# A change to a kernel

A Trainium2 kernel in raw Bass for eight cores. Each change is traced through the code before it is run; then its result is given, and at the end why.

## The inputs

From the reference program:

~~~python
D_MODEL = 1024
BATCH = 1
SEQ = 1024
DEPTH = 1
FOURIER_GROUPS = 8
FOURIER_GROUP_DIM = 128
FOURIER_WIDTH = FOURIER_GROUPS * FOURIER_GROUP_DIM
ATTN_HEAD_DIM = 64
N_HEADS = D_MODEL // (2 * ATTN_HEAD_DIM)
QK_WIDTH = N_HEADS * 2 * ATTN_HEAD_DIM
V_WIDTH = N_HEADS * 2 * ATTN_HEAD_DIM
IN_WIDTH = FOURIER_WIDTH + 2 * QK_WIDTH + V_WIDTH
N_BRANCHES = 2
D_FF = ((-(-8 * D_MODEL // 3) + 255) // 256) * 256
PLE_DIM = 256
Q_BLOCK = 128
RMS_EPS = 1e-6
kernel_name = "hybrid_fnet_diffattn_encoder_block"
_drawn_inputs = setup_inputs
def setup_inputs(seed: int = 0) -> dict:
    key = jax.random.key(seed)
    ks = jax.random.split(key, 24)
    f32 = jnp.float32
    def w(k, shape, fan_in):
        return jax.random.normal(k, shape, f32) * (fan_in ** -0.5)
    def gain(k, shape):
        return 1.0 + 0.02 * jax.random.normal(k, shape, f32)
    L = DEPTH
    return {
        "x": jax.random.normal(ks[0], (BATCH, SEQ, D_MODEL), f32),
        "p": jax.random.normal(ks[1], (DEPTH, BATCH, SEQ, PLE_DIM), f32),
        "g_mix": gain(ks[2], (L, D_MODEL)),
        "w_in": w(ks[3], (L, D_MODEL, IN_WIDTH), D_MODEL),
        "lambda_q1": 0.1 * jax.random.normal(ks[4], (L, ATTN_HEAD_DIM), f32),
        "lambda_k1": 0.1 * jax.random.normal(ks[5], (L, ATTN_HEAD_DIM), f32),
        "lambda_q2": 0.1 * jax.random.normal(ks[6], (L, ATTN_HEAD_DIM), f32),
        "lambda_k2": 0.1 * jax.random.normal(ks[7], (L, ATTN_HEAD_DIM), f32),
        "g_subln": gain(ks[8], (L, 2 * ATTN_HEAD_DIM)),
        "w_fourier_out": w(ks[9], (L, FOURIER_WIDTH, D_MODEL), FOURIER_WIDTH),
        "w_attn_out": w(ks[10], (L, V_WIDTH, D_MODEL), V_WIDTH),
        "w_branch_gate": w(ks[11], (L, D_MODEL, N_BRANCHES * D_MODEL), D_MODEL),
        "b_branch_gate": 0.02 * jax.random.normal(ks[12], (L, N_BRANCHES * D_MODEL), f32),
        "w_o": w(ks[13], (L, D_MODEL, D_MODEL), D_MODEL),
        "g_ffn": gain(ks[14], (L, D_MODEL)),
        "w_ffn_gate": w(ks[15], (L, D_MODEL, D_FF), D_MODEL),
        "w_ffn_up": w(ks[16], (L, D_MODEL, D_FF), D_MODEL),
        "w_ffn_down": w(ks[17], (L, D_FF, D_MODEL), D_FF),
        "g_ple": gain(ks[18], (L, D_MODEL)),
        "w_ple_gate": w(ks[19], (L, D_MODEL, D_MODEL), D_MODEL),
        "w_ple_proj": w(ks[20], (L, PLE_DIM, D_MODEL), PLE_DIM),
        "g_final": gain(ks[21], (D_MODEL,)),
    }
def setup_inputs(seed=0):
    import zlib
    import numpy as np
    out = dict(_drawn_inputs(seed))
    spreads = {}
    factors = {'g_mix': 3.477,
     'lambda_k1': 4.497,
     'lambda_q2': 4.742,
     'g_subln': 6.993,
     'b_branch_gate': 8.0,
     'g_ffn': 4.655,
     'g_ple': 8.0,
     'g_final': 2.75}
    for name, (base, spread) in spreads.items():
        noise = np.random.default_rng([zlib.crc32(name.encode()), seed]).standard_normal(out[name].shape)
        drawn = base * np.exp(spread * noise) if base else spread * noise
        out[name] = __import__('jax').numpy.asarray(drawn.astype(out[name].dtype))
    for name, factor in factors.items():
        out[name] = (out[name] * factor).astype(out[name].dtype)
    return out
~~~

## The kernel

This version passes the check below. Parts that the changes do not touch are left out, as marked.

~~~python
from contextlib import ExitStack
import concourse.bass as bass
from concourse import mybir
F32 = mybir.dt.float32
F32R = mybir.dt.float32r
ALU = mybir.AluOpType
ACT = mybir.ActivationFunctionType
CORES = 8
P = 128
SEQ = 1024
D = 1024
KT = D // P
TT = SEQ // P
HALF = 512
MIRROR = P // 2
GROUPS = 8
HEADS = 8
HD = 64
PAIRS = HEADS // 2
D_FF = 2816
PLE = 256
EPS = 1e-6
LAMBDA_INIT = 0.8 - 0.6
NJ = -(-D_FF // HALF)
FF_WIDTH = [min(HALF, D_FF - HALF * j) for j in range(NJ)]
CHUNK = 1024
RAW_SLOTS = 10
HI_SLOTS = 6
POOL_EVERY = 5
SCORE_SLOTS = 2
MORE_SLOTS = 6
def column_chunks(name, c0, width=HALF):
    per = CHUNK // width
    return [(name, per * q, per, c0, width) for q in range(KT // per)]
def row_chunks(name, first, count):
    return [(name, r, 1, 0, D) for r in range(first, first + count)]
def parts(kind):
    return 4 if kind in "VAO" else 2
def step_weights(s):
    kind, c = s[:2]
# ... lines 41 to 51 left out
    elif kind in ("FG", "FU"):
        chunks = column_chunks({"FG": "w_ffn_gate", "FU": "w_ffn_up"}[kind], HALF * c, FF_WIDTH[c])
    elif kind in COLUMNS:
# ... lines 55 to 60 left out
COLUMNS = {"Q": ("w_in", D), "U": ("w_in", 0), "G": ("w_branch_gate", 0), "F": ("w_fourier_out", 0),
           "A": ("w_attn_out", 0), "O": ("w_o", 0), "PG": ("w_ple_gate", 0)}
BESIDE_NORM = (("K", 0, 0), ("K", 1, 0))
ORDER = {
# ... lines 65 to 72 left out
ORDER = {engine: [(step[:-1], int(step[-1])) for step in steps.split()] for engine, steps in ORDER.items()}
XS_SLOTS = 3
X_IN_CHUNK = (6, 7, 8, 9)
def schedule():
    def unit(kind, c):
        return [(kind, c, n) for n in range(parts(kind))]
# ... lines 79 to 101 left out
SCHEDULE = schedule()
STREAM = []
FIRST, COUNT = {}, {}
for _s in list(BESIDE_NORM) + SCHEDULE:
    FIRST[_s], COUNT[_s] = len(STREAM), len(step_weights(_s))
    STREAM += step_weights(_s)
N_CHUNKS = len(STREAM)
MERGES = {("A", 0, 3): 0, ("A", 1, 3): 1}
MAKES_CHUNKS = {_s: _after[0][-1] != "T" and _after[0] not in ("CH", "OS", "ON")
                and _after not in MERGES and _second not in MERGES
                for _s, _after, _second in zip(SCHEDULE, SCHEDULE[1:] + [("end",)], SCHEDULE[2:] + [("end",)] * 2)}
WIDER = FIRST["V", PAIRS - 1, 0] + RAW_SLOTS
TURN = {}
for _s in list(BESIDE_NORM) + SCHEDULE:
    if _s[0] in "KV":
        TURN[_s] = len(TURN)
    elif _s[0] in "QUGFO" and _s[2] == 0:
        TURN[_s[:2]] = len(TURN)
GATES = {("G", 1, 0): 0, ("F", 0, 0): 1, ("A", 1, 1): 2, ("G", 3, 1): 3}
T_AT = {s: n for n, s in enumerate(s for s in SCHEDULE if s[0] == "T")}
K_AT = {s: n for n, s in enumerate(s for s in TURN if s[0] == "K")}
ST_AT = {s: n for n, s in enumerate(s for s in SCHEDULE if s[0] in ("oT", "mT", "x1T", "pT", "gT", "x2T"))}
ST_BANK = {"oT": (2, 3), "mT": (2, 3), "x1T": (0, 1), "pT": (4,), "gT": (6, 7) * 3, "x2T": (6, 7)}
def used_up():
    done, count = {}, 0
    for s in list(BESIDE_NORM) + SCHEDULE:
        if s[0] in "KV" or s[:2] == ("D", NJ - 1):
            count += COUNT[(*s[:2], 0)] if s[2] == (3 if s[0] == "V" else 1) else 0
        else:
            count += COUNT[s]
        done[s] = count
    return done
USED = used_up()
def slot(j):
    if j < WIDER:
        return (j - WIDER) % RAW_SLOTS
    return (j - WIDER + RAW_SLOTS) % (RAW_SLOTS + MORE_SLOTS)
def slot_loads(j):
    return sum(slot(i) == slot(j) for i in range(j + 1))
def on_pool(j):
    return j < len(BESIDE_NORM) or FIRST["Q", 0, 0] <= j < FIRST["PP", 0, 0] and j % POOL_EVERY == POOL_EVERY - 1
def lo_count(j, pool):
    return sum(on_pool(i) == pool for i in range(j + 1))
def tiles(ap):
    return ap.rearrange("p (f c) -> p f c", c=P)
def encoder_layer(nc, x, p, stream, g_mix, lambda_q1, lambda_k1, lambda_q2, lambda_k2, g_subln,
                  b_branch_gate, g_ffn, g_ple, g_final, ident_in, chan_in, pos_in, mask_in,
                  distance_in, q_scale_in, out):
    ctx = ExitStack()
    with ctx:
        arena_bytes = 212736
        ctx.enter_context(nc.sbuf_tensor("arena", [P, arena_bytes // 4], F32))
        base = 16512
        def place(name, at, shape, dt=F32):
            size = 4
            for n in shape[1:]:
                size *= n
            assert at % 32 == 0 and at + size <= arena_bytes, (name, at, size)
            return nc.alloc_sbuf_tensor_at(name, shape, dt, offset=base + at)
        def sem(name):
            return ctx.enter_context(nc.semaphore(name))
        K = 1024
        h_hi = place("h_hi", 0, [P, TT, KT, P], F32R)
        h_lo = place("h_lo", 32 * K, [P, TT, KT, P], F32R)
        HI, RAW = 64 * K, (64 + 4 * HI_SLOTS) * K
        w_hi_buf = [place(f"w_hi{r}", HI + 4 * K * r, [P, CHUNK], F32R) for r in range(HI_SLOTS)]
        raw_at = [RAW + 4 * K * r for r in range(RAW_SLOTS)] + [n * K for n in (184, 188, 8, 12, 16, 20)]
        w_raw = [place(f"w_raw{r}", at, [P, CHUNK]) for r, at in enumerate(raw_at)]
        w_lo_buf = [place(f"w_lo{r}", at, [P, CHUNK], F32R) for r, at in enumerate(raw_at)]
# ... lines 171 to 218 left out
        def column(name, n):
            used[0] += 32 * (-(-n // 8))
            return place(name, used[0] - 32 * (-(-n // 8)), [P, n])
# ... lines 222 to 227 left out
        r_mean, r_rstd = column("r_mean", 4), column("r_rstd", 4)
        r_sum, shifted = column("r_sum", 1), column("shifted", TT + HEADS + 3)
        neg_half, eps_col = column("neg_half", 1), column("eps_col", 1)
        x_own = place("x_own", 128 * K, [P, D])
        gain_ffn = place("gain_ffn", 132 * K, [P, D])
        gain_ple = place("gain_ple", 136 * K, [P, D])
        gain_final = place("gain_final", 140 * K, [P, D])
        p_raw = place("p_raw", 180 * K, [P, PLE])
        pt_hi = place("pt_hi", 181 * K, [P, PLE // P, P], F32R)
        pt_lo = place("pt_lo", 182 * K, [P, PLE // P, P], F32R)
        xg = place("xg", 4 * K, [P, D])
        silu = [place(f"silu{r}", (24 + 2 * r) * K, [P, HALF]) for r in range(2)]
        gu = [place(f"gu{r}", (28 + 2 * r) * K, [P, HALF]) for r in range(2)]
        gt_hi = [place(f"gt_hi{r}", (36 + 2 * r) * K, [P, 4, P], F32R) for r in range(2)]
        gt_lo = [place(f"gt_lo{r}", (40 + 2 * r) * K, [P, 4, P], F32R) for r in range(2)]
        ot_hi = place("ot_hi", 36 * K, [P, KT, P], F32R)
        ot_lo = place("ot_lo", 40 * K, [P, KT, P], F32R)
        mt_hi = place("mt_hi", 24 * K, [P, KT, P], F32R)
        mt_lo = place("mt_lo", 28 * K, [P, KT, P], F32R)
        x1t_hi = place("x1t_hi", 44 * K, [P, KT, P], F32R)
        x1t_lo = place("x1t_lo", 48 * K, [P, KT, P], F32R)
        gated_a = place("gated_a", 52 * K, [P, D])
        merged = place("merged", 56 * K, [P, D])
        x1 = place("x1", 60 * K, [P, D])
        x2 = place("x2", 148 * K, [P, D])
        x2t_hi = place("x2t_hi", 152 * K, [P, KT, P], F32R)
        x2t_lo = place("x2t_lo", 156 * K, [P, KT, P], F32R)
        ple = place("ple", 160 * K, [P, D])
        x3 = place("x3", 164 * K, [P, D])
        junk = place("junk", 168 * K, [P, D])
        x3g = place("x3g", 172 * K, [P, D])
        y = place("y", 176 * K, [P, D])
        banks = ctx.enter_context(nc.psum_tensor("banks", [P, 8, HALF], F32))
        def bank(i, lo=0, hi=HALF):
            return banks[:, i, lo:hi]
        def half(n):
            return slice(n * HALF, (n + 1) * HALF)
# ... lines 265 to 270 left out
        raw_in = [sem(f"raw_in{r}") for r in range(RAW_SLOTS + MORE_SLOTS)]
        w_hi, w_lo_dve, w_lo_pool, chunk_done = sem("w_hi"), sem("w_lo_dve"), sem("w_lo_pool"), sem("chunk_done")
# ... lines 273 to 279 left out
        q_tp, q_his, q_los = sem("q_tp"), sem("q_his"), sem("q_los")
        lam_dots, lam_exped, lam_ready, sub_ready = sem("lam_dots"), sem("lam_exped"), sem("lam_ready"), sem("sub_ready")
        score_done, biased, max_ready, exped = sem("score_done"), sem("biased"), sem("max_ready"), sem("exped")
        inv_done, coef_done, diff_done = sem("inv_done"), sem("coef_done"), sem("diff_done")
        t_done, t_his, t_los = sem("t_done"), sem("t_his"), sem("t_los")
        pv_done, o_parted, o_summed = sem("pv_done"), sem("o_parted"), sem("o_summed")
        o_sq, o_inv, o_done = sem("o_sq"), sem("o_inv"), sem("o_done")
        at_done, at_hid, at_lod = sem("at_done"), sem("at_hid"), sem("at_lod")
        chan_hid, chan_lod, ut_done, ut_copied = sem("chan_hid"), sem("chan_lod"), sem("ut_done"), sem("ut_copied")
        fold_step, b_done, b_hid = sem("fold_step"), sem("b_done"), sem("b_hid")
        b1_lod, b2_lod = sem("b1_lod"), sem("b2_lod")
        ch_done, ft_hid, ft_lod = sem("ch_done"), sem("ft_hid"), sem("ft_lod")
        st_done, st_his, st_los = sem("st_done"), sem("st_his"), sem("st_los")
        sig_done, gated, m_done, xg_done = sem("sig_done"), sem("gated"), sem("m_done"), sem("xg_done")
        x_added, r_sq, r_summed, r_inv = sem("x_added"), sem("r_sq"), sem("r_summed"), sem("r_inv")
        silu_done, gu_done, d_half = sem("silu_done"), sem("gu_done"), sem("d_half")
        ple_sig, ple_mul, x3_done, x3g_done = sem("ple_sig"), sem("ple_mul"), sem("x3_done"), sem("x3g_done")
        y_done = [sem(f"y_done{n}") for n in range(2)]
        out_stored = sem("out_stored")
        block = ctx.enter_context(nc.Block())
        def ge(eng, s, value):
            if value > 0:
                eng.wait_ge(s, value)
        def product_done(s):
            kind, c = s[:2]
            if kind == "K" and s[2] == 0:
                return k_half, c + 1
            if kind == "V" and s[2] < 3:
                return v_part, 3 * c + s[2] + 1
            if s == ("D", NJ - 1, 0):
                return d_half, 1
            return chunk_done, USED[s]
        gates = (gate_f, gate_a)
        def turn_of(s):
            return TURN.get(s, TURN.get(s[:2]))
        def turn_bank(turn):
            return bank(6 + turn % 2)
        def pair_tiles(ap):
            return ap.rearrange("p (t e) -> p t e", e=2 * P)
        def st_width(s):
            return {"pT": PLE // P, "gT": FF_WIDTH[s[1]] // P if s[0] == "gT" else 0}.get(s[0], 4)
        def st_dst(s):
            kind, n = s
            part = slice(4 * n, 4 * n + 4)
            if kind == "oT":
                return ot_hi[:, part, :], ot_lo[:, part, :]
            if kind == "mT":
                return mt_hi[:, part, :], mt_lo[:, part, :]
            if kind == "x1T":
                return x1t_hi[:, part, :], x1t_lo[:, part, :]
            if kind == "pT":
                return pt_hi[:], pt_lo[:]
            if kind == "gT":
                return gt_hi[n % 2][:, 0:st_width(s), :], gt_lo[n % 2][:, 0:st_width(s), :]
            return x2t_hi[:, part, :], x2t_lo[:, part, :]
        def st_bank(s):
            return bank(ST_BANK[s[0]][s[1]], 0, P * st_width(s))
        @block.sync
        def _(sp):
            def load_chunk(j):
                if WIDER <= j < WIDER + SCORE_SLOTS:
                    sp.wait_ge(score_done, 2 * HEADS)
                elif WIDER <= j < WIDER + MORE_SLOTS:
                    sp.wait_ge(chunk_done, USED["V", PAIRS - 1, 3])
                elif j in X_IN_CHUNK:
                    sp.wait_ge(xs_lod, TT - len(X_IN_CHUNK) + X_IN_CHUNK.index(j) + 1)
                else:
                    ge(sp, chunk_done, j - (RAW_SLOTS if j < WIDER else RAW_SLOTS + MORE_SLOTS) + 1)
                sp.dma_start(w_raw[slot(j)][:], stream[j]).then_inc(raw_in[slot(j)], 16)
            def load_x(t):
                sp.dma_start(x_tiles[t][:], x[t]).then_inc(x_in[t], 16)
            def load_bias(n, gate):
                sp.dma_start(gate[:], b_branch_gate[:, n * D:(n + 1) * D].to_broadcast([P, D])).then_inc(bias_in[n], 16)
# ... lines 353 to 366 left out
            for j in range(FIRST["K", 1, 0] + 1, N_CHUNKS):
# ... lines 368 to 379 left out
                if j == WIDER - 1:
                    sp.wait_ge(score_done, 2 * HEADS)
                    sp.dma_start(x_own[:], x[0]).then_inc(late_in, 16)
                    sp.dma_start(gain_ffn[:], g_ffn.to_broadcast([P, D])).then_inc(late_in, 16)
# ... lines 384 to 386 left out
                        .then_inc(late_in, 16)
            for n in range(2):
                sp.wait_ge(y_done[n], 1)
                sp.dma_start(out[:, half(n)], y[:, half(n)]).then_inc(out_stored, 16)
            sp.wait_ge(out_stored, 32)
        @block.gpsimd
        def _(pool):
            made, shifts = [0], [0]
            def inverse_rms(rstd, mean, eps, done):
                n = shifts[0] = shifts[0] + 1
                nc.gpsimd.tensor_tensor(shifted[:, n - 1:n], mean, eps, ALU.add).then_inc(shift_done, 1)
                pool.wait_ge(shift_done, n)
                nc.gpsimd.tensor_tensor(rstd, shifted[:, n - 1:n], neg_half[:], ALU.pow).then_inc(done, 1)
            def own_los_until(n):
                for i in range(made[0], min(n, N_CHUNKS)):
                    if on_pool(i):
                        pool.wait_ge(w_hi, i + 1)
                        nc.gpsimd.tensor_tensor(w_lo_buf[slot(i)][:], w_raw[slot(i)][:],
                                                w_hi_buf[i % HI_SLOTS][:].bitcast(F32), ALU.subtract)\
                            .then_inc(w_lo_pool, 1)
                made[0] = max(made[0], n)
            nc.gpsimd.memset(neg_half[:], -0.5).then_inc(pool_ready, 1)
            nc.gpsimd.memset(eps_col[:], EPS).then_inc(pool_ready, 1)
            pool.wait_ge(pool_ready, 2)
            for step, t in ORDER["gpsimd"]:
                if step == "rms":
                    pool.wait_ge(x_sq, t + 1)
                    inverse_rms(x_rstd[:, t:t + 1], x_mean[:, t:t + 1], eps_col[:], x_inv)
                elif step == "chunk":
                    own_los_until(t + 1)
                else:
                    pool.wait_ge(xs_hid, t + 1)
                    ge(pool, a_done, t - XS_SLOTS + 1)
                    r = t % XS_SLOTS
                    nc.gpsimd.tensor_tensor(xs_lo[r][:], x_tiles[t][:], xs_hi[r][:].bitcast(F32),
                                            ALU.subtract).then_inc(xs_lod, 1)
            pool.wait_ge(sub_in, 16)
            nc.gpsimd.tensor_scalar(sub_gain[:], sub_gain[:], 1.0 - LAMBDA_INIT, None, ALU.mult)\
                .then_inc(sub_ready, 1)
            own_los_until(HI_SLOTS)
            for s in SCHEDULE:
                kind, c = s[:2]
                if kind == "OS":
                    pool.wait_ge(o_sq, c + 1)
                    inverse_rms(o_rstd[:, c:c + 1], o_mean[:, c:c + 1], o_eps[:, c:c + 1], o_inv)
                elif s == ("UT", 1):
                    pool.wait_ge(chan_hid, 1)
                    nc.gpsimd.tensor_tensor(chan_lo[:], chan_raw[:], chan_hi[:].bitcast(F32), ALU.subtract)\
                        .then_inc(chan_lod, 1)
                    pool.wait_ge(b_hid, 1)
                    nc.gpsimd.tensor_tensor(b1_lo[:], b1[:], b1_hi[:].bitcast(F32), ALU.subtract).then_inc(b1_lod, 1)
                elif s in (("x1T", 1), ("x2T", 1)):
                    n = 0 if kind == "x1T" else 1
                    pool.wait_ge(r_sq, n + 1)
                    inverse_rms(r_rstd[:, n:n + 1], r_mean[:, n:n + 1], eps_col[:], r_inv)
                if MAKES_CHUNKS[s]:
                    own_los_until(USED[s] + HI_SLOTS)
            pool.wait_ge(r_sq, 3)
            nc.gpsimd.tensor_tensor(r_sum[:], r_mean[:, 2:3], eps_col[:], ALU.add).then_inc(r_summed, 1)
            pool.wait_ge(r_summed, 1)
            pool.wait_ge(r_sq, 4)
            inverse_rms(r_rstd[:, 2:3], r_mean[:, 3:4], r_sum[:], r_inv)
        @block.scalar
        def _(act):
            made = [0]
            def his_until(n):
                for i in range(made[0], min(n, N_CHUNKS)):
                    act.wait_ge(raw_in[slot(i)], 16 * slot_loads(i))
                    ge(act, chunk_done, i - HI_SLOTS + 1)
                    nc.scalar.copy(w_hi_buf[i % HI_SLOTS][:], w_raw[slot(i)][:]).then_inc(w_hi, 1)
                made[0] = max(made[0], n)
            def square(src, dst, mean, done, width=D):
                nc.scalar.activation(dst, src, ACT.Square, scale=width ** -0.5, accum_out=mean).then_inc(done, 1)
            def natural_hi(t):
                act.wait_ge(xn_done, t + 1)
                ge(act, a_done, t - XS_SLOTS + 1)
                nc.scalar.copy(xs_hi[t % XS_SLOTS][:], x_tiles[t][:]).then_inc(xs_hid, 1)
            def transposed_hi(t):
                for n in range(2):
                    act.wait_ge(n_tp, 2 * t + n + 1)
                    nc.scalar.copy(h_hi[:, t, 4 * n:4 * n + 4, :], tiles(bank(2 * (t % 2) + n))).then_inc(n_hi, 1)
            def keys_hi(s):
                c, n = s[1:]
                act.wait_ge(*product_done(s))
                src = turn_bank(TURN[s])
                for i in range(2):
                    ins = nc.scalar.copy(k2[c % 2][own[i], i, half(n)], src[own[i], :])
                ins.then_inc(k_his, 1)
            def square_x(t):
                act.wait_ge(x_in[t], 16)
                square(x_tiles[t][:], x_squares[t][:], x_mean[:, t:t + 1], x_sq)
            for step, t in ORDER["scalar"]:
# ... lines 479 to 488 left out
                else:
                    act.wait_ge(pos_ld, 16)
                    nc.scalar.copy(pos_hi[:], pos_raw[:]).then_inc(pos_hid, 1)
            his_until(HI_SLOTS)
            for s in SCHEDULE:
# ... lines 494 to 496 left out
                elif s == ("PS", TT - 1):
                    for n in range(2):
                        act.wait_ge(a_done, TT + n)
                        nc.scalar.copy(a_nat[:, half(n)], bank(4 + n)).then_inc(a_copied, 1)
                elif kind == "QT":
                    act.wait_ge(q_tp, c + 1)
# ... lines 503 to 508 left out
                elif kind == "V":
                    act.wait_ge(*product_done(s))
                    ge(act, pv_done, 2 * c)
                    nc.scalar.copy(v2[:, 2 * s[2]:2 * s[2] + 2, 0, :], pair_tiles(turn_bank(TURN[s]))).then_inc(v_his, 1)
                elif kind == "S":
                    if c == 0:
# ... lines 515 to 521 left out
                elif kind == "T":
                    act.wait_ge(t_done, T_AT[s] + 1)
                    ge(act, pv_done, c)
                    nc.scalar.copy(wt_hi[:, 4 * s[2]:4 * s[2] + 4, :], tiles(bank(4))).then_inc(t_his, 1)
                elif kind == "PV":
                    act.wait_ge(pv_done, c + 1)
                    ge(act, o_done, c)
                    nc.scalar.copy(o_part[:], bank(5, P, 2 * P)).then_inc(o_parted, 1)
                elif kind == "OS":
                    act.wait_ge(o_summed, c + 1)
                    square(o_sum[:], o_part[:], o_mean[:, c:c + 1], o_sq, P)
                elif kind == "AT":
                    act.wait_ge(at_done, c + 1)
                    nc.scalar.copy(at_hi[:, 4 * c:4 * c + 4, :], tiles(bank(c))).then_inc(at_hid, 1)
                elif kind == "UT":
                    act.wait_ge(ut_done, c + 1)
                    nc.scalar.copy(ut[:, 4 * c:4 * c + 4, :], tiles(bank(2 + c))).then_inc(ut_copied, 1)
                    if c == 1:
                        act.wait_ge(chan_ld, 32)
                        nc.scalar.copy(chan_hi[:], chan_raw[:]).then_inc(chan_hid, 1)
                elif kind == "CH":
                    for n in range(2):
                        act.wait_ge(ch_done, n + 1)
                        nc.scalar.copy(ft_hi[:, 4 * n:4 * n + 4, :], tiles(bank(n))).then_inc(ft_hid, 1)
                elif s == ("Q", 1, 1):
                    for n, (src, dst) in enumerate(((b1, b1_hi), (b2, b2_hi))):
                        act.wait_ge(b_done, n + 1)
                        nc.scalar.copy(dst[:], src[:]).then_inc(b_hid, 1)
                elif s in GATES:
                    act.wait_ge(turn_read, TURN["G", GATES[s]] + 1)
                    gate = gates[GATES[s] // 2][:, half(GATES[s] % 2)]
                    nc.scalar.activation(gate, gate, ACT.Sigmoid).then_inc(sig_done, 1)
                elif s in ST_AT:
                    act.wait_ge(st_done, ST_AT[s] + 1)
                    nc.scalar.copy(st_dst(s)[0], tiles(st_bank(s))).then_inc(st_his, 1)
                    if s == ("x1T", 1):
                        act.wait_ge(turn_read, TURN["O", 1] + 1)
                        square(x1[:], junk[:], r_mean[:, 0:1], r_sq)
                    if s == ("x2T", 1):
                        act.wait_ge(x_added, 2)
                        square(x2[:], junk[:], r_mean[:, 1:2], r_sq)
                elif kind == "FG" and s[2] == 1:
                    act.wait_ge(*product_done(s))
                    act.wait_ge(r_inv, 1)
                    ge(act, gu_done, c - 1)
                    w = FF_WIDTH[c]
                    nc.scalar.activation(silu[c % 2][:, 0:w], bank(c % 2, 0, w), ACT.Silu, scale=r_rstd[:, 0:1])\
                        .then_inc(silu_done, 1)
                elif kind == "PG" and s[2] == 1:
                    act.wait_ge(*product_done(s))
                    act.wait_ge(r_inv, 2)
                    nc.scalar.activation(ple[:, half(c)], bank(2 + c), ACT.Sigmoid, scale=r_rstd[:, 1:2])\
                        .then_inc(ple_sig, 1)
                if MAKES_CHUNKS[s]:
                    his_until(USED[s] + HI_SLOTS)
            for n in range(2):
                act.wait_ge(x3_done, n + 1)
                square(x3[:, half(n)], junk[:, half(n)], r_mean[:, 2 + n:3 + n], r_sq)
            act.wait_ge(r_inv, 3)
            act.wait_ge(x3g_done, 1)
            nc.scalar.activation(y[:, half(0)], x3g[:, half(0)], ACT.Copy, scale=r_rstd[:, 2:3]).then_inc(y_done[0], 1)
        @block.vector
        def _(dve):
            made = [0]
            def lo_part(dst, src, hi):
                return nc.vector.tensor_tensor(dst, src, hi.bitcast(F32), ALU.subtract)
            def los_until(n):
                for i in range(made[0], min(n, N_CHUNKS)):
                    if not on_pool(i):
                        dve.wait_ge(w_hi, i + 1)
                        lo_part(w_lo_buf[slot(i)][:], w_raw[slot(i)][:], w_hi_buf[i % HI_SLOTS][:])\
                            .then_inc(w_lo_dve, 1)
                made[0] = max(made[0], n)
            def normed(t):
                dve.wait_ge(gain_in, 16)
                dve.wait_ge(x_inv, t + 1)
                nc.vector.scalar_tensor_tensor(x_tiles[t][:], x_tiles[t][:], x_rstd[:, t:t + 1], gain_mix[:],
                                               ALU.mult, ALU.mult).then_inc(xn_done, 1)
            def keys_lo(s):
                c, n = s[1:]
                dve.wait_ge(k_his, K_AT[s] + 1)
                src = turn_bank(TURN[s])
                for i in range(2):
                    ins = nc.vector.tensor_tensor(k2[c % 2][own[1 - i], i, half(n)], src[own[i], :],
                                                  k2[c % 2][own[i], i, half(n)].bitcast(F32), ALU.subtract)
                ins.then_inc(turn_read, 1)
            def queries(c):
                dve.wait_ge(q_scale_ld, 16)
                dve.wait_ge(chunk_done, USED["Q", c, 1])
                nc.vector.tensor_tensor(tiles(q_nat[:, half(c)]), tiles(turn_bank(TURN["Q", c])),
                                        q_scale[:, 4 * c:4 * c + 4].unsqueeze(2).broadcast_to([P, 4, P]), ALU.mult)\
                    .then_inc(turn_read, 1)
            for step, t in ORDER["vector"]:
                if step == "norm":
                    normed(t)
                elif step == "turn":
                    for n in range(2):
                        dve.wait_ge(n_hi, 2 * t + n + 1)
                        part = (slice(None), t, slice(4 * n, 4 * n + 4), slice(None))
                        lo_part(h_lo[part], tiles(bank(2 * (t % 2) + n)), h_hi[part]).then_inc(n_lo, 1)
                elif step == "keys":
                    keys_lo(BESIDE_NORM[t])
                else:
                    dve.wait_ge(pos_hid, 1)
                    lo_part(pos_lo[:], pos_raw[:], pos_hi[:]).then_inc(pos_lod, 1)
            dve.wait_ge(lam_in, 64)
            for r in range(2):
# ... lines 629 to 631 left out
            def diff(h):
                sum0, sum1 = exp_sum[:, 2 * h:2 * h + 1], exp_sum[:, 2 * h + 1:2 * h + 2]
                col = slice(h, h + 1)
                dve.wait_ge(exped, 2 * h + 2)
                nc.vector.reciprocal(inv_sum[:, col], sum1).then_inc(inv_done, 1)
                nc.vector.scalar_tensor_tensor(o_eps[:, col], sum0, EPS, sum0, ALU.mult, ALU.mult)
                dve.wait_ge(inv_done, h + 1)
                nc.vector.scalar_tensor_tensor(coef[:, col], sum0, neg_lam[:], inv_sum[:, col], ALU.mult, ALU.mult)\
                    .then_inc(coef_done, 1)
                dve.wait_ge(coef_done, h + 1)
                nc.vector.scalar_tensor_tensor(probs[0][:], probs[1][:], coef[:, col], probs[0][:],
                                               ALU.mult, ALU.add).then_inc(diff_done, 1)
            def fold():
                cos, sin = ut[:, :, 0:MIRROR], ut[:, :, MIRROR:P]
                m = mask[:].unsqueeze(1).broadcast_to([P, GROUPS, MIRROR])
                nc.vector.tensor_tensor(b2[:, :, MIRROR:P], sin, m, ALU.mult).then_inc(fold_step, 1)
                nc.vector.tensor_tensor(mixed[:], cos, m, ALU.mult).then_inc(fold_step, 1)
                nc.vector.tensor_copy(b1[:, :, 0:MIRROR], cos)
                dve.wait_ge(fold_step, 2)
                nc.vector.tensor_tensor(kept[:], sin, b2[:, :, MIRROR:P], ALU.subtract).then_inc(fold_step, 1)
                dve.wait_ge(fold_step, 3)
                nc.vector.tensor_tensor(b1[:, :, MIRROR:P], mixed[:], kept[:], ALU.add).then_inc(b_done, 1)
                nc.vector.tensor_scalar(b2[:, :, 0:MIRROR], b2[:, :, MIRROR:P], -1.0, None, ALU.mult)\
                    .then_inc(b_done, 1)
            for s in SCHEDULE:
# ... lines 657 to 659 left out
                elif kind == "Q" and s[2] == 1:
                    queries(c)
                    if c == 1:
                        dve.wait_ge(b_hid, 2)
                        lo_part(b2_lo[:], b2[:], b2_hi[:]).then_inc(b2_lod, 1)
                elif kind == "QT":
                    dve.wait_ge(q_his, c + 1)
# ... lines 667 to 671 left out
                elif kind == "V":
                    dve.wait_ge(v_his, 4 * c + s[2] + 1)
                    toks = slice(2 * s[2], 2 * s[2] + 2)
                    lo_part(v2[:, toks, 1, :], pair_tiles(turn_bank(TURN[s])), v2[:, toks, 0, :]).then_inc(turn_read, 1)
                elif kind == "S":
                    if c == 0:
                        dve.wait_ge(distance_ld, 16)
                        dve.wait_ge(lam_exped, 1)
                        nc.vector.scalar_tensor_tensor(neg_lam[:], lam_exp[:, 1:2], -LAMBDA_INIT, lam_exp[:, 0:1],
                                                       ALU.add, ALU.subtract).then_inc(lam_ready, 1)
                        dve.wait_ge(lam_ready, 1)
                    for i in range(2):
# ... lines 684 to 686 left out
                        nc.vector.tensor_tensor_reduce(
                            probs[i][:], banks[:, 2 * i:2 * i + 2, :].rearrange("p b n -> p (b n)"),
                            distance[:], 1.0, -3.0e38, ALU.add, ALU.max, row_max[:, col]).then_inc(biased, 1)
                        dve.wait_ge(biased, 2 * c + i + 1)
                        nc.vector.tensor_scalar(neg_max[:, col], row_max[:, col], -(2.0 ** -(c + 1)), None, ALU.mult)\
                            .then_inc(max_ready, 1)
                    diff(c)
                elif kind == "T":
                    dve.wait_ge(t_his, T_AT[s] + 1)
                    part = (slice(None), slice(4 * s[2], 4 * s[2] + 4), slice(None))
                    lo_part(wt_lo[part], tiles(bank(4)), wt_hi[part]).then_inc(t_los, 1)
                elif kind == "AT":
                    dve.wait_ge(at_hid, c + 1)
                    part = (slice(None), slice(4 * c, 4 * c + 4), slice(None))
                    lo_part(at_lo[part], tiles(bank(c)), at_hi[part]).then_inc(at_lod, 1)
                elif kind == "OS":
                    dve.wait_ge(o_parted, c + 1)
# ... lines 704 to 721 left out
                elif kind == "CH":
                    for n in range(2):
                        dve.wait_ge(ft_hid, n + 1)
                        part = (slice(None), slice(4 * n, 4 * n + 4), slice(None))
                        lo_part(ft_lo[part], tiles(bank(n)), ft_hi[part]).then_inc(ft_lod, 1)
                elif kind == "F" and s[2] == 1:
                    dve.wait_ge(*product_done(s))
# ... lines 729 to 748 left out
                elif s in ST_AT:
                    dve.wait_ge(st_his, ST_AT[s] + 1)
                    hi, lo = st_dst(s)
                    lo_part(lo, tiles(st_bank(s)), hi).then_inc(st_los, 1)
                elif kind == "FU" and s[2] == 1:
                    w = FF_WIDTH[c]
# ... lines 755 to 761 left out
                elif kind == "D" and c == NJ - 1:
# ... lines 763 to 766 left out
                    nc.vector.tensor_tensor(xg[:, half(n)], x2[:, half(n)], gain_ple[:, half(n)], ALU.mult)\
                        .then_inc(xg_done, 1)
                elif kind == "PG" and s[2] == 1:
                    dve.wait_ge(ple_sig, c + 1)
                    nc.vector.tensor_tensor(ple[:, half(c)], bank(c), ple[:, half(c)], ALU.mult).then_inc(ple_mul, 1)
# ... lines 772 to 774 left out
                    dve.wait_ge(x3_done, c + 1)
                    nc.vector.tensor_tensor(x3g[:, half(c)], x3[:, half(c)], gain_final[:, half(c)], ALU.mult)\
                        .then_inc(x3g_done, 1)
                if MAKES_CHUNKS[s]:
                    los_until(USED[s] + HI_SLOTS)
            dve.wait_ge(r_inv, 3)
            dve.wait_ge(x3g_done, 2)
            nc.vector.tensor_scalar(y[:, half(1)], x3g[:, half(1)], r_rstd[:, 2:3], None, ALU.mult).then_inc(y_done[1], 1)
        @block.tensor
        def _(pe):
            def passes(out_ap, a_hi, a_lo, b_hi, b_lo, first, last):
                for q, (a, b) in enumerate(((a_hi, b_hi), (a_hi, b_lo), (a_lo, b_hi))):
                    ins = nc.tensor.matmul(out_ap, a, b, start=first and q == 0, stop=last and q == 2)
                return ins
            def chunk(j, width):
                pe.wait_ge(w_hi, j + 1)
                if on_pool(j):
                    pe.wait_ge(w_lo_pool, lo_count(j, True))
                else:
                    pe.wait_ge(w_lo_dve, lo_count(j, False))
                return [b[:].rearrange("p (k n) -> p k n", n=width)
                        for b in (w_hi_buf[j % HI_SLOTS], w_lo_buf[slot(j)])]
            def columns(s, out_ap, a_hi, a_lo, width=HALF):
                per = CHUNK // width
                for q in range(COUNT[s]):
                    hi, lo = chunk(FIRST[s] + q, width)
                    for i in range(per):
                        k = per * (COUNT[s] * s[2] + q) + i
                        ins = passes(out_ap, a_hi[:, k, :], a_lo[:, k, :], hi[:, i, :], lo[:, i, :],
                                     k == 0, k == KT - 1)
                    ins.then_inc(chunk_done, 1)
            def transposes(out_bank, src, n, done):
                for f in range(n):
                    ins = nc.tensor.transpose(bank(out_bank, f * P, (f + 1) * P), src[:, f * P:(f + 1) * P], ident[:])
                ins.then_inc(done, 1)
            own_hi, own_lo = h_hi[:, 0, :, :], h_lo[:, 0, :, :]
            def turn_starts(s):
                if s[0] in "KV" or s[2] == 0:
                    ge(pe, turn_read, turn_of(s) - 1)
            def keys(s):
                c, n = s[1:]
                turn_starts(s)
                pe.wait_ge(n_lo, TT * (n + 1))
                hi, lo = chunk(FIRST["K", c, 0], P)
                toks = slice(4 * n, 4 * n + 4)
                for k in range(KT):
                    ins = passes(tiles(turn_bank(TURN[s])), hi[:, k, :], lo[:, k, :], h_hi[:, toks, k, :],
                                 h_lo[:, toks, k, :], k == 0, k == KT - 1)
                ins.then_inc(chunk_done if n else k_half, 1)
            def position_sums(t):
                pe.wait_ge(xs_lod, t + 1)
                pe.wait_ge(pos_lod, 1)
                for n in range(2):
                    ins = passes(bank(4 + n), pos_hi[:, t, :], pos_lo[:, t, :], xs_hi[t % XS_SLOTS][:, half(n)],
                                 xs_lo[t % XS_SLOTS][:, half(n)], t == 0, t == TT - 1)
                    if t == TT - 1 or n == 1:
                        ins.then_inc(a_done, 1)
# ... lines 832 to 842 left out
            for s in SCHEDULE:
# ... lines 844 to 850 left out
                elif kind == "V":
                    parts = [chunk(FIRST[kind, c, 0] + q, 2 * P) for q in range(2)]
                    for i in range(2):
                        t = 2 * s[2] + i
                        for k in range(KT):
# ... lines 856 to 858 left out
                            if t == TT - 1 and k % 4 == 3:
                                ins.then_inc(chunk_done, 1)
                    if s[2] < 3:
                        ins.then_inc(v_part, 1)
# ... lines 863 to 926 left out
                elif kind == "A":
                    pe.wait_ge(biased, 2 * HEADS)
                    pe.wait_ge(st_los, ST_AT["oT", s[2] // 2] + 1)
                    columns(s, bank(c), ot_hi, ot_lo)
# ... lines 931 to 933 left out
                elif s in ST_AT:
                    if kind == "oT":
                        pe.wait_ge(o_done, 4 * (c + 1))
                        pe.wait_ge(biased, 2 * HEADS)
                        src = o_nat[:, half(c)]
                    elif kind == "mT":
# ... lines 940 to 953 left out
                        if c >= 2:
                            pe.wait_ge(st_los, ST_AT["gT", c - 2] + 1)
                        src = gu[c % 2][:]
                    else:
                        pe.wait_ge(xg_done, 3 + c)
                        pe.wait_ge(st_los, ST_AT["gT", NJ - 2 + c] + 1)
                        src = xg[:, half(c)]
                    transposes(ST_BANK[kind][c], src, st_width(s), st_done)
                elif kind in ("FG", "FU"):
                    w = FF_WIDTH[c]
                    if s[2] == 0:
                        if c >= 2:
                            pe.wait_ge(*((silu_done, c - 1) if kind == "FG" else (gu_done, c - 1)))
                        else:
                            pe.wait_ge(st_los, ST_AT["x1T" if kind == "FG" else "mT", c] + 1)
                    pe.wait_ge(st_los, ST_AT["x1T", s[2]] + 1)
                    columns(s, bank((0 if kind == "FG" else 2) + c % 2, 0, w), x1t_hi, x1t_lo, w)
                elif kind == "D":
                    if c == s[2] == 0:
                        pe.wait_ge(o_summed, HEADS)
                        pe.wait_ge(st_los, ST_AT["pT", 0] + 1)
                    last = c == NJ - 1
                    n_rows = COUNT[kind, c, 0] if last else 2
                    for i in range(n_rows):
                        row = (4 * c - 2 if last else 4 * c + 2 * s[2]) + i
                        pe.wait_ge(st_los, ST_AT["gT", row // 4] + 1)
                        hi, lo = chunk((FIRST[kind, c, 0] if last else FIRST[s]) + i, D)
                        for n in (s[2],) if last else range(2):
                            ins = passes(bank(4 + n),
                                         gt_hi[row // 4 % 2][:, row % 4, :], gt_lo[row // 4 % 2][:, row % 4, :],
                                         hi[:, 0, half(n)], lo[:, 0, half(n)], row == 0, row == D_FF // P - 1)
                        if not last or s[2] == 1:
                            ins.then_inc(chunk_done, 1)
                    if last and s[2] == 0:
                        ins.then_inc(d_half, 1)
                elif kind == "PP":
                    pe.wait_ge(st_los, ST_AT["pT", 0] + 1)
                    pe.wait_ge(silu_done, NJ)
                    k = s[2]
                    hi, lo = chunk(FIRST[s], D)
                    for n in range(2):
                        ins = passes(bank(n), pt_hi[:, k, :], pt_lo[:, k, :], hi[:, 0, half(n)], lo[:, 0, half(n)],
                                     k == 0, k == PLE // P - 1)
                    ins.then_inc(chunk_done, 1)
                elif kind == "PG":
                    pe.wait_ge(gu_done, NJ)
                    pe.wait_ge(st_los, ST_AT["x2T", s[2]] + 1)
                    columns(s, bank(2 + c), x2t_hi, x2t_lo)
VECTORS = ["g_mix", "lambda_q1", "lambda_k1", "lambda_q2", "lambda_k2", "g_subln", "b_branch_gate",
           "g_ffn", "g_ple", "g_final"]
def core_tokens(c):
    near = [MIRROR * c + i for i in range(MIRROR)]
    return near + [SEQ - k if k else SEQ // 2 for k in near]
def token_order(c):
    mine = core_tokens(c)
    return mine + [t for t in range(SEQ) if t not in set(mine)]
# ... lines 1010 to 1026 left out
def kernel(**inputs):
# ... lines 1028 to 1032 left out
    for j, (name, k, n, c0, width) in enumerate(STREAM):
# ... lines 1034 to 1043 left out
    args = [nc.dram_tensor(n, a.shape, _mybir.dt.from_np(a.dtype), kind="ExternalInput").ap()
            for n, a in maps[0].items()]
    args.append(nc.dram_tensor("out_0_dram", (P, D), _mybir.dt.float32, kind="ExternalOutput").ap())
# ... lines 1047 to 1053 left out
~~~

## The check

Each version is built for the chip and then run in the instruction-level simulator with its race detector on. The run must end, and the outputs must be finite and agree with the reference within bounds. A version can fail by a data race, a semaphore race, a deadlock, NaN or inf, wrong values, a read of memory that it has not written, or a refusal by the build. The simulator fills memory that was never written with NaN and refuses most reads of bytes that still belong to an earlier tile. The race detector takes semaphore waits and drains, with what follows from them, as order. Queue order serves between TensorE's matmuls and transposes, except in the row-tile case below; on another engine it does not order a compute instruction's write after an earlier compute instruction's read, whatever the distance. It also counts as data races, when nothing orders them, two engines on one PSUM bank and 32-partition quadrant, reads included; two matmuls from different row tiles of one tiling mode into one bank and quadrant; and two Pool instructions in which different Q7 cores both read or both write the same 16 partitions, the cores being counted from each operand's start partition. A wait on an engine's compute instruction covers its earlier compute instructions. Most reads of SBUF or PSUM bytes last written under another tensor's name are refused, padding included.

## Change 1, to the kernel above

~~~diff
--- before.py
+++ after.py
@@ -140,8 +140,18 @@
     return sum(slot(i) == slot(j) for i in range(j + 1))
 def on_pool(j):
     return j < len(BESIDE_NORM) or FIRST["Q", 0, 0] <= j < FIRST["PP", 0, 0] and j % POOL_EVERY == POOL_EVERY - 1
+def whole(j):
+    return FIRST["FG", 0, 0] <= j < FIRST["PP", 0, 0] and WHOLE_STEP[j] in ("FG", "FU") and j % WHOLE_EVERY == 0
+WHOLE_EVERY = 4
+WHOLE_STEP = {FIRST[_s] + _n: _s[0] for _s in SCHEDULE for _n in range(COUNT[_s])}
+def hi_count(j):
+    return sum(not whole(i) for i in range(j + 1))
+def hi_slot(j):
+    return (hi_count(j) - 1) % HI_SLOTS
+def hi_owner(j):
+    return [i for i in range(j) if not whole(i)][-HI_SLOTS]
 def lo_count(j, pool):
-    return sum(on_pool(i) == pool for i in range(j + 1))
+    return sum(on_pool(i) == pool and not whole(i) for i in range(j + 1))
 def tiles(ap):
     return ap.rearrange("p (f c) -> p f c", c=P)
 def encoder_layer(nc, x, p, stream, g_mix, lambda_q1, lambda_k1, lambda_q2, lambda_k2, g_subln,
@@ -246,6 +256,7 @@
         mt_lo = place("mt_lo", 28 * K, [P, KT, P], F32R)
         x1t_hi = place("x1t_hi", 44 * K, [P, KT, P], F32R)
         x1t_lo = place("x1t_lo", 48 * K, [P, KT, P], F32R)
+        x1t = place("x1t", 176 * K, [P, KT, P])
         gated_a = place("gated_a", 52 * K, [P, D])
         merged = place("merged", 56 * K, [P, D])
         x1 = place("x1", 60 * K, [P, D])
@@ -292,6 +303,7 @@
         st_done, st_his, st_los = sem("st_done"), sem("st_his"), sem("st_los")
         sig_done, gated, m_done, xg_done = sem("sig_done"), sem("gated"), sem("m_done"), sem("xg_done")
         x_added, r_sq, r_summed, r_inv = sem("x_added"), sem("r_sq"), sem("r_summed"), sem("r_inv")
+        x1t_done = sem("x1t_done")
         silu_done, gu_done, d_half = sem("silu_done"), sem("gu_done"), sem("d_half")
         ple_sig, ple_mul, x3_done, x3g_done = sem("ple_sig"), sem("ple_mul"), sem("x3_done"), sem("x3g_done")
         y_done = [sem(f"y_done{n}") for n in range(2)]
@@ -399,10 +411,10 @@
                 nc.gpsimd.tensor_tensor(rstd, shifted[:, n - 1:n], neg_half[:], ALU.pow).then_inc(done, 1)
             def own_los_until(n):
                 for i in range(made[0], min(n, N_CHUNKS)):
-                    if on_pool(i):
-                        pool.wait_ge(w_hi, i + 1)
+                    if on_pool(i) and not whole(i):
+                        pool.wait_ge(w_hi, hi_count(i))
                         nc.gpsimd.tensor_tensor(w_lo_buf[slot(i)][:], w_raw[slot(i)][:],
-                                                w_hi_buf[i % HI_SLOTS][:].bitcast(F32), ALU.subtract)\
+                                                w_hi_buf[hi_slot(i)][:].bitcast(F32), ALU.subtract)\
                             .then_inc(w_lo_pool, 1)
                 made[0] = max(made[0], n)
             nc.gpsimd.memset(neg_half[:], -0.5).then_inc(pool_ready, 1)
@@ -451,9 +463,12 @@
             made = [0]
             def his_until(n):
                 for i in range(made[0], min(n, N_CHUNKS)):
+                    if whole(i):
+                        continue
                     act.wait_ge(raw_in[slot(i)], 16 * slot_loads(i))
-                    ge(act, chunk_done, i - HI_SLOTS + 1)
-                    nc.scalar.copy(w_hi_buf[i % HI_SLOTS][:], w_raw[slot(i)][:]).then_inc(w_hi, 1)
+                    if hi_count(i) > HI_SLOTS:
+                        act.wait_ge(chunk_done, hi_owner(i) + 1)
+                    nc.scalar.copy(w_hi_buf[hi_slot(i)][:], w_raw[slot(i)][:]).then_inc(w_hi, 1)
                 made[0] = max(made[0], n)
             def square(src, dst, mean, done, width=D):
                 nc.scalar.activation(dst, src, ACT.Square, scale=width ** -0.5, accum_out=mean).then_inc(done, 1)
@@ -553,6 +568,9 @@
                     nc.scalar.activation(gate, gate, ACT.Sigmoid).then_inc(sig_done, 1)
                 elif s in ST_AT:
                     act.wait_ge(st_done, ST_AT[s] + 1)
+                    if kind == "x1T":
+                        act.wait_ge(biased, 2 * HEADS)
+                        nc.scalar.copy(x1t[:, 4 * c:4 * c + 4, :], tiles(st_bank(s))).then_inc(x1t_done, 1)
                     nc.scalar.copy(st_dst(s)[0], tiles(st_bank(s))).then_inc(st_his, 1)
                     if s == ("x1T", 1):
                         act.wait_ge(turn_read, TURN["O", 1] + 1)
@@ -587,9 +605,9 @@
                 return nc.vector.tensor_tensor(dst, src, hi.bitcast(F32), ALU.subtract)
             def los_until(n):
                 for i in range(made[0], min(n, N_CHUNKS)):
-                    if not on_pool(i):
-                        dve.wait_ge(w_hi, i + 1)
-                        lo_part(w_lo_buf[slot(i)][:], w_raw[slot(i)][:], w_hi_buf[i % HI_SLOTS][:])\
+                    if not on_pool(i) and not whole(i):
+                        dve.wait_ge(w_hi, hi_count(i))
+                        lo_part(w_lo_buf[slot(i)][:], w_raw[slot(i)][:], w_hi_buf[hi_slot(i)][:])\
                             .then_inc(w_lo_dve, 1)
                 made[0] = max(made[0], n)
             def normed(t):
@@ -787,17 +805,27 @@
                     ins = nc.tensor.matmul(out_ap, a, b, start=first and q == 0, stop=last and q == 2)
                 return ins
             def chunk(j, width):
-                pe.wait_ge(w_hi, j + 1)
+                pe.wait_ge(w_hi, hi_count(j))
                 if on_pool(j):
                     pe.wait_ge(w_lo_pool, lo_count(j, True))
                 else:
                     pe.wait_ge(w_lo_dve, lo_count(j, False))
                 return [b[:].rearrange("p (k n) -> p k n", n=width)
-                        for b in (w_hi_buf[j % HI_SLOTS], w_lo_buf[slot(j)])]
+                        for b in (w_hi_buf[hi_slot(j)], w_lo_buf[slot(j)])]
             def columns(s, out_ap, a_hi, a_lo, width=HALF):
                 per = CHUNK // width
                 for q in range(COUNT[s]):
-                    hi, lo = chunk(FIRST[s] + q, width)
+                    j = FIRST[s] + q
+                    if whole(j):
+                        pe.wait_ge(raw_in[slot(j)], 16 * slot_loads(j))
+                        raw = w_raw[slot(j)][:].rearrange("p (k n) -> p k n", n=width)
+                        for i in range(per):
+                            k = per * (COUNT[s] * s[2] + q) + i
+                            pe.wait_ge(x1t_done, k // 4 + 1)
+                            ins = nc.tensor.matmul(out_ap, x1t[:, k, :], raw[:, i, :], start=k == 0, stop=k == KT - 1)
+                        ins.then_inc(chunk_done, 1)
+                        continue
+                    hi, lo = chunk(j, width)
                     for i in range(per):
                         k = per * (COUNT[s] * s[2] + q) + i
                         ins = passes(out_ap, a_hi[:, k, :], a_lo[:, k, :], hi[:, i, :], lo[:, i, :],
@@ -966,6 +994,8 @@
                             pe.wait_ge(*((silu_done, c - 1) if kind == "FG" else (gu_done, c - 1)))
                         else:
                             pe.wait_ge(st_los, ST_AT["x1T" if kind == "FG" else "mT", c] + 1)
+                            if kind == "FG":
+                                pe.wait_ge(x1t_done, c + 1)
                     pe.wait_ge(st_los, ST_AT["x1T", s[2]] + 1)
                     columns(s, bank((0 if kind == "FG" else 2) + c % 2, 0, w), x1t_hi, x1t_lo, w)
                 elif kind == "D":
~~~

### Trace

1. Hunks in order.
   - `whole`, `WHOLE_EVERY`, `WHOLE_STEP`, `hi_count`, `hi_slot`, `hi_owner` and a changed `lo_count` renumber the hi and lo chunk products.
   - `x1t` is an F32 tensor, 4 KiB per partition, at 176 K.
   - `x1t_done` is a new semaphore.
   - Pool, ACT and DVE skip whole chunks and wait by `hi_count`.
   - ACT makes an extra copy of banks 0 and 1 at `x1T`.
   - PE `chunk` uses the new numbers. `columns` gets a branch with one fp32 matmul per k from `w_raw` and `x1t`.
   - `FG` gets one more wait.

2. Name resolution. `WHOLE_EVERY` and `WHOLE_STEP` are module globals defined after `whole`, whose body runs only when called; both exist by then. `WHOLE_STEP[j]` is looked up only for FG-start <= j < PP-start. `STREAM` is built by appending `step_weights(_s)` with `FIRST` and `COUNT` taken at the same time, so every j there has a key. The final D step with index 1 appears in `used_up` as sharing index 0's chunks; its count lies in partly left-out `step_weights`. A zero count adds no key. No KeyError is visible.

3. Hi ring numbers. Take the first FG chunk as j = f, and suppose f is a multiple of 4 for the trial. For j < f, `hi_count(j)` = j+1 and `hi_slot(j)` = j % 6, as before. At f the chunk is whole. At f+1, `hi_count` = f+1 and the slot is f % 6. `hi_owner(f+1)` takes the sixth from last of 0..f-1, which is f-6, and (f-6) % 6 = f % 6. The wait is `chunk_done` >= f-5, so PE has finished f-6.
   Middle trip, i = f+5, with f and f+4 whole: `hi_count` = f+4 and the slot is (f+3) % 6. The non-whole list ends f-2, f-1, f+1, f+2, f+3, so its sixth from last is f-3, of slot (f-3) % 6 = (f+3) % 6. They match.
   If D chunks follow, `whole` is false and the ring simply advances. At the last PG chunk the same rule applies. The owner is always the previous occupant of the slot.

4. Could ACT overwrite a hi slot while DVE or Pool still reads it? The owner's PE use waits for `w_lo_dve` or `w_lo_pool`, and `chunk_done` follows it. The lo read of that slot therefore precedes the overwrite.

5. Lo counts. `lo_count(j, pool)` counts chunks with `on_pool(i) == pool and not whole(i)`, and the producers increment under exactly that condition. A chunk that is both Pool's and whole gives no increment and no count. PE calls `chunk(j)` only for non-whole j: `columns` branches first, and K, V, D and PP steps are never whole. The waits agree with the increments.

6. Deadlock by chunk making. After step s, ACT makes chunks below `USED[s] + 6`. The largest i is USED+5. Its owner is at most i-6 = USED-1, giving a wait of at most USED[s], as before or weaker. Skipped raw waits only remove dependencies. DVE and Pool wait for hi copies of the same index range, made at the same step. No new cycle arises.

7. Raw slot of a whole chunk. SP writes `w_raw[slot(j)]`, incrementing `raw_in[slot(j)]` by 16. PE does `pe.wait_ge(raw_in[slot(j)], 16 * slot_loads(j))`, so all 16 parts have landed; the Trainium skill's page "DMA: Bandwidth & Descriptors" says only the full 16 means that. Could the next load into the slot begin early? It waits for `chunk_done` >= j+1, which the whole branch increments on its last matmul, after that PE wait. So one load is in flight per semaphore, and no foreign increment can meet the wait.
   Is the name right? `w_lo_buf` shares these bytes, but no lo is made for a whole j, and the last writer is the DMA under `w_raw`. The read is of its own name.

8. `chunk_done` order. Each whole chunk adds one, at the same place in PE order. Per FG step of width 512, `COUNT` is 2 and per is 2; the sum still reaches `USED[s]`. The Trainium skill's page "TensorE: Matmul & The Clock Gate" says matmuls complete in program order, so the last matmul's increment covers earlier ones. ACT's SiLU and DVE's FU reader wait as before.

9. Indices in the new branch. Step 0 gives k = 0..3, so `x1t_done` >= 1; step 1 gives k = 4..7, so >= 2. For c = 5, width 256, per is 4 and COUNT 1: k = 4*s[2]+i, again 0..3 and 4..7. `raw` is [P, 4, 256], and the output is bank columns 0..255. In bounds.

10. Accumulation. If the k = 0 chunk is whole, `start=k == 0` clears the bank once. Later `passes` at k > 0 have start False and add. If k = 0 is not whole, q = 0 starts and later whole matmuls add. FG uses banks 0/1 and FU 2/3, one open group per bank. Mixing fp32 and F32R passes in one group writes fp32 sums either way.

11. Operand rules. Stationary `x1t[:, k, :]` is [128,128] F32, moving is [128,512] or [128,256] F32, and output is at most one bank. Both operands are plain F32, and the printed PE transposes already work on fp32 data. No F32R operand is fed with unrounded bytes. The builder's view of differing dtypes across a group is not stated by the Trainium skill; each instruction is uniform.

12. Values. ACT copies the same transposed bank into `x1t` unrounded, then into `x1t_hi`; lo is the remainder. A whole product is hence `xg` times the full weight, closer to the reference than three passes. `stream` chunks are laid out the same for both branches, since `w_hi` was a flat copy of `w_raw` viewed with the same rearrange.

13. Bank hazards at `x1T`. ACT now reads bank 0 or 1 twice. DVE reads after `st_his`, which follows both copies. PE's first FG write to bank 0 waits `st_los` for x1T 0, to bank 1 for x1T 1, and these cover ACT through DVE. The bank is never shared at one time.

14. Bytes of `x1t`, 176 K to 180 K. Printed neighbours are `x3g` (172–176 K), `p_raw` (from 180 K) and `y` (exactly 176 K). `y` is written by ACT after `r_inv` 3 and by DVE after `r_inv` 3 and `x3g_done` 2. That chain runs back through x3, PG products and `chunk_done`, past all FG and FU matmuls. Nothing reads `x1t` after that, and the output DMA reads under `y`.
   Earlier occupants are in left-out lines. The added `act.wait_ge(biased, 2 * HEADS)` awaits all 16 score reductions, a count the loop reaches, so an attention-time reader such as `distance` would be ordered. Gates and merge inputs are consumed before the last mT, which `st_done` of x1T already implies. A long-lived constant there cannot be excluded from the printed lines, nor is one shown.

15. Visibility of `x1t`: written by ACT with `x1t_done`, counted 1 then 2. PE waits for k//4+1. The ACT copies for n = 0 and 1 are in queue order, and the wait in the FG branch for c = 0, 1 asks at most 2 after `st_los` has already implied it. FU relies on the wait inside `columns`. No wait exceeds the supply.

16. Weighing. Ring renumbering, lo counts, raw-slot release and accumulation flags all close. The riskiest new access is PE's direct read of `w_raw[slot(j)]`, closed by `pe.wait_ge(raw_in[slot(j)], 16 * slot_loads(j))` on one side and the `chunk_done` increment on the other. The remaining doubt is the unseen tenant of 176 K. The forecast is a pass.

Verdict before the run: it passes the check (chance of passing: 84 in 100).

### Result

The version passed the check. It also gave the right result on a Trainium2 chip.

## Why change 1 passed

A near version failed with a data race:

~~~text
PsumBankConflict: PSUM bank conflict (core 0): DVE READ(banks) and the earlier Activation READ(banks) both use PSUM bank 0, partitions 0-31, and nothing orders them: the earlier instruction is Activation instruction #234 and engine DVE is only synchronized with Activation instructions through #233.
Prior Instruction I-1256 : ACT TensorCopy wait:S[biased]>=16 out=[dt.float32@x1t_196_set:[[1024, 128], [1, 512]]] in=[dt.float32@banks_set:[[4096, 128], [1, 512]]]  update:S[x1t_done]++1
[cut]
~~~

From that version to this one:

~~~diff
--- before.py
+++ after.py
@@ -569,8 +569,8 @@
                 elif s in ST_AT:
                     act.wait_ge(st_done, ST_AT[s] + 1)
-                    nc.scalar.copy(st_dst(s)[0], tiles(st_bank(s))).then_inc(st_his, 1)
                     if kind == "x1T":
                         act.wait_ge(biased, 2 * HEADS)
                         nc.scalar.copy(x1t[:, 4 * c:4 * c + 4, :], tiles(st_bank(s))).then_inc(x1t_done, 1)
+                    nc.scalar.copy(st_dst(s)[0], tiles(st_bank(s))).then_inc(st_his, 1)
                     if s == ("x1T", 1):
                         act.wait_ge(turn_read, TURN["O", 1] + 1)
~~~

The easiest place to break is the second ACT read of PSUM bank 0 or 1 at `x1T`. DVE reads the same bank for `lo_part(lo, tiles(st_bank(s)), hi)` after only `dve.wait_ge(st_his, ST_AT[s] + 1)`; it never waits for `x1t_done`. In this version the `x1t` copy is issued before the copy that ends in `.then_inc(st_his, 1)`. By the check's rule, a wait on an engine's compute instruction covers its earlier compute instructions, so DVE starts after both reads. PE's later FG writes are behind DVE through `st_los`.

The near version puts the `x1t` copy after the `st_his` copy. Its message names that copy, I-1256, which updates `x1t_done`. It is Activation #234, while DVE is synchronized only through #233, likely the `st_his` copy. Nothing orders the two reads of bank 0. The Trainium skill's PSUM page counts two engines reading one bank and quadrant together as a collision, so the hazard is real on the chip, though no chip run of the near version is shown (not run).

The rest holds too: `hi_owner` names the last user of each hi slot, `lo_count` matches the producers, and PE reads `w_raw` only after the full load.

The trace in hindsight. Step 13 decided it: "DVE reads after `st_his`, which follows both copies", exactly the order that the near version reverses. The trace ranked the direct read of `w_raw` as riskiest, though the near version shows that the copy order was the sharper edge. The clean run settles step 11's doubt about F32 and F32R matmuls in one accumulation group, and step 14's doubt about the earlier tenant of 176 K. Step 14's account of gates and merge inputs, and step 8's `COUNT` of 2, rested on partly left-out lines.

To carry over. When an engine gains a second read of a PSUM bank that another engine reads next, check that the new read is issued no later than the compute instruction whose semaphore the other engine waits for, that the other engine waits for the new read's own semaphore, or that other waits or drains, with what follows from them, order the two reads.
